# A change to a kernel

A Trainium2 kernel in raw Bass. Each change is traced through the code before it is run; then its result is given, and at the end why.

## The inputs

From the reference program:

~~~python
D_MODEL = 1024
BATCH = 1
SEQ = 512
DEPTH = 1
HEAD_DIM = 64
FOX_HEADS = 8
NSA_HEADS = 8
NSA_KV_GROUPS = 2
NSA_REP = NSA_HEADS // NSA_KV_GROUPS
CMP_BLOCK = 32
CMP_STRIDE = 16
CMP_HIDDEN = 256
SLC_BLOCK = 64
SLC_TOPK = 16
WINDOW = 512
Q_BLOCK = 128
REL_BUCKETS = 32
REL_MAX_DIST = 128
D_FF = 4 * D_MODEL
RMS_EPS = 1e-6
NEG_INF = -1e30
FORCED_SCORE = 1e4
SCALE = HEAD_DIM ** -0.5
FOX_W = FOX_HEADS * HEAD_DIM
NSA_W = NSA_HEADS * HEAD_DIM
KV_W = NSA_KV_GROUPS * HEAD_DIM
IN_SPLITS = (FOX_W, FOX_W, FOX_W, FOX_HEADS,
             NSA_W, KV_W, KV_W, KV_W, KV_W, KV_W, KV_W, 3 * NSA_HEADS,
             D_MODEL, D_MODEL)
IN_WIDTH = sum(IN_SPLITS)
N_META = 16
BLOCK = 128
PAD = BLOCK - N_META
WINDOW_2 = 128
A_HEADS = 8
A_KV_HEADS = 2
A_HEAD_DIM = 64
B_HEADS = 8
B_HEAD_DIM = 64
B_Q_RANK = 256
B_KV_RANK = 128
IDX_HEADS = 4
IDX_DIM = 64
TOPK_MAX = 256
N_BUCKETS = 32
MAX_DISTANCE = 128
TOTAL_HEADS = A_HEADS + B_HEADS
EPS = 1e-6
NEG = -1e30
def setup_inputs(seed=0):
    out = dict(first_inputs(seed))
    for name, value in second_inputs(seed + 1).items():
        if name != "x":
            out[name + "_2"] = value
    return out
def setup_inputs(seed=0):
    import zlib
    import numpy as np
    out = dict(_drawn_inputs(seed))
    spreads = {}
    factors = {'cmp_pe_k': 4.62,
     'b_gates_2': 8.0,
     'q_norm_g_2': 8.0,
     'kv_norm_g_2': 4.542,
     'idx_k_ln_g_2': 4.916,
     'idx_k_ln_b_2': 8.0,
     'sinks_2': 29.869,
     'rel_bias_2': 2.739,
     'ffn_norm_g_2': 3.489}
    for name, (base, spread) in spreads.items():
        noise = np.random.default_rng([zlib.crc32(name.encode()), seed]).standard_normal(out[name].shape)
        drawn = base * np.exp(spread * noise) if base else spread * noise
        out[name] = jnp.asarray(drawn.astype(out[name].dtype))
    for name, factor in factors.items():
        out[name] = (out[name] * factor).astype(out[name].dtype)
    return out
~~~

## The kernel

This version passes the check below. Parts that the changes do not touch are left out, as marked.

~~~python
from contextlib import ExitStack
import numpy as np
import concourse.bass as bass
from concourse import mybir
F = mybir.dt.float32
R = mybir.dt.float32r
BF = mybir.dt.bfloat16
ALU = mybir.AluOpType
ACT = mybir.ActivationFunctionType
AX = mybir.AxisListType
T = 512
NM = 16
TM = T + NM
D = 1024
H = 8
# ... lines 16 to 21 left out
NREP = -3e38
EPS = 1e-6
NOH = 1024
NR_ = 672
# ... lines 26 to 59 left out
def C(fn, *args, **kw):
    return lambda: fn(*args, **kw)
def build(nc, d, out):
    tiles = tile_list()
    with ExitStack() as ctx:
        def sb(name, shape, dt=F):
            return ctx.enter_context(nc.sbuf_tensor(name, shape, dt))
        def sem(name):
            return ctx.enter_context(nc.semaphore(name))
        nds = [0]
        class Queue:
            def __init__(self, name, eng):
                self.eng, self.sem, self.n, self.q, self.seen = eng, sem(name), 0, [], {}
            def wait(self, *toks):
                for tok in toks:
                    if tok is None:
                        continue
                    if isinstance(tok, list):
                        self.wait(*tok)
                        continue
                    s, v = tok
                    if self.seen.get(id(s), 0) < v:
                        self.seen[id(s)] = v
                        self.q.append(lambda s=s, v=v: self.eng.wait_ge(s, v))
            def op(self, fn, *toks, inc=True):
                self.wait(*toks)
                if not inc:
                    self.q.append(fn)
                    return None
                self.n += 1
                self.q.append(lambda: fn().then_inc(self.sem, 1))
                return (self.sem, self.n)
            def dma(self, dst, src, ds, *toks):
                self.wait(*toks)
                if ds is None:
                    nds[0] += 1
                    ds = [sem(f"s_dma{nds[0]}"), 0]
                self.q.append(lambda: self.eng.dma_start(dst, src).then_inc(ds[0], 16))
                ds[1] += 16
                return (ds[0], ds[1])
        PE = Queue("s_pe", nc.tensor)
        DV = Queue("s_dv", nc.vector)
        AC = Queue("s_ac", nc.scalar)
        PL = Queue("s_pl", nc.gpsimd)
        SP = Queue("s_sp", nc.sync)
        pe, dv, ac, pl = nc.tensor, nc.vector, nc.scalar, nc.gpsimd
        def dsem(name):
            return [sem(name), 0]
        Ah, Al = sb("Ah", [128, 8, TM], R), sb("Al", [128, 8, TM], R)
        Bh, Bl = sb("Bh", [128, 8, T], R), sb("Bl", [128, 8, T], R)
        WH = [sb(f"WH{i}", [128, 1024], R) for i in range(SPL)]
        WL = [sb(f"WL{i}", [128, 1024], R) for i in range(SPL)]
        WR = [sb(f"WR{i}", [128, 1024]) for i in range(RAW)]
        XT = sb("XT", [128, 8 * TM])
        AR = sb("AR", [128, 20288])
        CTX = sb("CTX", [128, 2 * T])
# ... lines 116 to 127 stand in the diff
        vals = CST[:, 187:191]
        qn = CST[:, 192:194]
        kvn = CST[:, 194:195]
# ... lines 131 to 139 stand in the diff
        loaded, ready = {}, {}
        st = {"dma": 0, "split": 0, "use": 0, "ns": 0}
        def load_tile():
            j = st["dma"]
            if j >= len(tiles):
                return
            st["dma"] += 1
            s, n = j % RAW, tiles[j][2]
            loaded[j] = SP.dma(WR[s][:, 0:n], d["w"][j, :, 0:n], raw_sem[s], raw_free[s])
        for _ in range(RAW):
            load_tile()
        def split_tile():
# ... lines 152 to 155 left out
            name, _, n, split = tiles[j]
# ... lines 157 to 160 left out
            p = st["ns"] % SPL
            st["ns"] += 1
            hi = AC.op(C(ac.copy, WH[p][:, 0:n], WR[s][:, 0:n]), loaded[j], split_free[p])
            lo = DV.op(C(dv.tensor_tensor, WL[p][:, 0:n], WR[s][:, 0:n], WH[p][:, 0:n].bitcast(F), ALU.subtract),
                       hi, loaded[j], split_free[p])
# ... lines 166 to 171 stand in the diff
            st["use"] += 1
            while st["split"] <= j + (SPL - 1 if tiles[j][3] else 0) and st["split"] < len(tiles):
# ... lines 174 to 179 stand in the diff
            if tiles[j][3]:
                split_free[ready[j][1]] = tok
            else:
                raw_free[j % RAW] = tok
                load_tile()
        def mm(o, l, r, start, stop, *toks, inc=False):
            return PE.op(C(pe.matmul, o, l, r, start=start, stop=stop), *toks, inc=inc)
        def feat(name, src, nk, o, *toks, kmap=None, ncol=T, cols=None, om=None, skip0=0):
            j, p = next_tile(name)
            PE.wait(*toks)
            w = cols or (lambda W, k: W[:, k * 128:(k + 1) * 128])
            sh, sl = src
            for k in range(nk):
                PE.wait(kmap[k] if kmap else None)
                a, b = w(WH[p], k), w(WL[p], k)
                s0, e = k == 0, k == nk - 1
                mm(o, a, sh(k, 0, T), s0, False)
                mm(o, a, sl(k, 0, T), False, False)
                last = mm(o, b, sh(k, 0, T), False, e, inc=e)
            if om is not None:
                for k in range(nk):
                    a, b = w(WH[p], k), w(WL[p], k)
                    s0, e = k == 0, k == nk - 1
                    mm(om, a, sh(k, T, TM), s0, False)
                    mm(om, a, sl(k, T, TM), False, False)
                    last = mm(om, b, sh(k, T, TM), False, e, inc=e)
            tile_done(j, last)
# ... lines 207 to 272 stand in the diff
        NQ = AR[:, 8192:10240].rearrange("p (a t) -> p a t", a=4)
        KS = AR[:, 10240:11264].rearrange("p (g t) -> p g t", g=2)
        KW = AR[:, 11264:12288].rearrange("p (g t) -> p g t", g=2)
        V2 = AR[:, 12288:13312].rearrange("p (a t) -> p a t", a=4)
        FG = AR[:, 13312:13440].rearrange("p (a t) -> p a t", a=4)
        BC = AR[:, 13440:14432].rearrange("p (a h n) -> p a h n", a=4, h=H)
        MK = AR[:, 14432:14944]
        EB = [AR[:, 14944 + 528 * i:15472 + 528 * i] for i in range(2)]
        PB = [AR[:, 16000 + 528 * i:16528 + 528 * i] for i in range(2)]
        PTB = [AR[:, 17056 + 640 * i:17696 + 640 * i] for i in range(2)]
        OB = [AR[:, 18336 + 512 * i:18848 + 512 * i] for i in range(2)]
        OT = AR[:, 19360:19872]
        SM = AR[:, 19872:20288]
# ... lines 286 to 316 left out
        def toep(dst, c0, base, width, *toks):
            tk = []
            for a in range(8):
                src = bass.AP(tensor=d["scr"].tensor, offset=c0 * 16 * NR_ + base - 16 * a,
                              ap=[[NR_ - 1, 16], [16 * NR_, H], [1, width]])
                tk.append(PL.dma(dst[16 * a:16 * a + 16, :, :], src, None, *toks))
            return tk
        bf_tok = toep(BFX, 0, 143, T, g_tok, done)
        arena_tok = [done, last, gt, g_tok]
        AC.wait(done)
        DV.wait(done)
        nb = [0]
        def pb():
            nb[0] += 1
            return nb[0] % 2
# ... lines 332 to 340 left out
        def tokmajor(name, widths, n, ks, mt=False, banks=(0, 1, 2, 3), mbank=None):
            k = 0
            for q, cnt in enumerate(ks):
                j, p = next_tile(name)
                for a in range(4):
                    PE.wait(free[banks[a]])
                    for kk in range(cnt):
                        kx = k + kk
                        PE.wait(hk[kx])
# ... lines 350 to 355 left out
                if mt:
                    PE.wait(free[mbank])
                    for kk in range(cnt):
                        kx = k + kk
                        PE.wait(hk[kx])
# ... lines 361 to 378 left out
        LF = OB[0][0:8, :]
        LT = OB[1][0:8, :]
# ... lines 381 to 383 left out
        t1 = DV.op(C(dv.tensor_scalar, LF, bank(4)[0:8, :], bfor, None, ALU.add), last, arena_tok)
        free[4] = t1
        t2 = DV.op(C(dv.scalar_tensor_tensor, out=LT, in0=LF, scalar=-1.0, in1=LF, op0=ALU.mult, op1=ALU.max), t1)
        t3 = AC.op(C(ac.activation, LT, LT, ACT.Exp, scale=-1.0), t2)
        t3 = AC.op(C(ac.activation, LT, LT, ACT.Ln, bias=1.0), t3)
        t4 = DV.op(C(dv.scalar_tensor_tensor, out=LF, in0=LF, scalar=0.0, in1=LT, op0=ALU.min,
                                                   op1=ALU.subtract), t3)
        t4 = DV.op(C(dv.memset, LT, 1.0), t4)
        ct_tok = DV.op(C(dv.tensor_tensor_scan, CTX[0:8, 0:T], LT, LF, 0.0, ALU.mult, ALU.add), t4)
        cn_tok = DV.op(C(dv.tensor_scalar, CTX[0:8, T:2 * T], CTX[0:8, 0:T], -1.0, None, ALU.mult), ct_tok)
        t1 = AC.op(C(ac.activation, GT, FG[:, :, 8:32].rearrange("p a (h b) -> p a h b", h=H), ACT.Tanh,
                                         scale=0.5), fg_tok)
# ... lines 396 to 401 left out
        for i in range(2):
            b = pb()
            t = feat("kv", hA, 8, bank(b), free[b])
            X = XKV[i]
# ... lines 406 to 413 left out
        for i, X in ((0, KS), (1, KW)):
# ... lines 415 to 429 left out
        UU = OT
        for i, name in ((0, "w1k"), (1, "w1v")):
            PE.wait([free[b] for b in (2, 3, 4, 5)], ks_tok[1], kv_all, c2_tok)
# ... lines 433 to 498 left out
        def group(qT, kTf, bias, blocks, Vf, extra, toks, vtoks, done):
# ... lines 500 to 505 left out
            for h in range(H):
                u = {}
                def scores(h=h, u=u):
# ... lines 509 to 512 left out
                    PE.wait([free[2], free[3]] if wide else free[b], toks)
# ... lines 514 to 531 left out
                def turn(h=h, u=u):
# ... lines 533 to 536 left out
                    PE.wait([free[4], free[5]] if big else free[b], u["x"])
# ... lines 538 to 550 left out
                    c0, c1 = 128 * first, 128 * nslot
# ... lines 552 to 556 left out
                def values(h=h, u=u):
                    PE.wait(u["tk"], vtoks, free[ob] if h == 0 else None)
                    o = bank(ob)[:, 64 * h:64 * h + 64]
                    for m, (c, w) in enumerate(blocks):
                        pv = mm(o, u["pt"][0:w, 128 * m:128 * m + 128], Vf(h, m), m == 0, m == nslot - 1,
                                inc=m == nslot - 1)
# ... lines 563 to 568 left out
        def finish(pv, x, ob, gs, o, mult, toks, first=True, tmp=None):
            t = DV.op(C(dv.reciprocal, rcp[gs], rsm[gs]), x)
            if mult is not None:
                t = DV.op(C(dv.tensor_tensor, rcp[gs], rcp[gs], mult, ALU.mult), t, toks)
            dst = o if first else tmp
            t = DV.op(C(dv.tensor_tensor,
                dst.rearrange("p (h d) -> p h d", h=H), bank(ob).rearrange("p (h d) -> p h d", h=H),
                rcp[gs][:, :].rearrange("p (h u) -> p h u", u=1).to_broadcast([128, H, HD]), ALU.mult), t, pv, toks)
            free[ob] = t
            gfree[gs] = t
            if not first:
                t = DV.op(C(dv.tensor_tensor, o, o, tmp, ALU.add), t)
            return t
        def to_B(o, qt, k0, tok, b):
# ... lines 583 to 585 left out
            hi = Bh[:, k0:k0 + 4, 128 * qt:128 * qt + 128]
            lo = Bl[:, k0:k0 + 4, 128 * qt:128 * qt + 128]
            src = bank(b).rearrange("p (a c) -> p a c", a=4)
# ... lines 589 to 592 left out
        b_tok = []
# ... lines 594 to 597 left out
        for qt in range(4):
# ... lines 599 to 603 left out
            def done(pv, x, ob, gs, qt=qt):
# ... lines 605 to 616 left out
        ON = [FQ[:, 2, :], FQ[:, 3, :], FK[:, 0, :], FK[:, 1, :]]
        alld_tok = [(PE.sem, PE.n), (DV.sem, DV.n)]
        onf = [None] * 4
        for qt in range(4):
# ... lines 621 to 626 left out
            PE.wait(free[2], free[3], kc_tok, nq_tok)
            for h in range(H):
                last = mm(bank(2 + h % 2)[:, 31 * (h // 2):31 * (h // 2) + 31], nqh(h)[:, q0:q0 + 128],
                          kcT[64 * (h % 2):64 * (h % 2) + 64, 31 * (h // 4):31 * (h // 4) + 31], True, True,
                          inc=h == H - 1)
# ... lines 632 to 645 left out
            PE.wait(free[4], free[5], x)
# ... lines 647 to 654 left out
            PE.wait(tk, vc_tok, free[ob])
# ... lines 656 to 662 left out
        for qt in range(4):
            q0 = 128 * qt
            for br, KX, v0 in ((1, KS, 0), (2, KW, 128)):
                def done(pv, x, ob, gs, qt=qt, br=br):
                    onf[qt] = t = finish(pv, x, ob, gs, ON[qt], GT[:, qt, :, br], [onf[qt], gate_tok], first=False,
                                         tmp=OT2[br - 1])
                    def turn_out():
                        _, bt = to_B(ON[qt], qt, 4, t, qt % 2)
                        b_tok.append(bt)
                    if br == 2:
                        later.append([3, turn_out])
                group(lambda h, q0=q0: nqh(h)[:, q0:q0 + 128],
                      lambda h, a, b, KX=KX: KX[64 * (h % 2):64 * (h % 2) + 64, h // 4, a:b],
                      lambda h, q0=q0: BFX[:, h, 384 - q0:512], [(128 * m, 128) for m in range(qt + 1)],
# ... lines 677 to 683 stand in the diff
            gf, tf = [None] * 4, [None] * 4
            mt = []
            ga, gb, br, wo, bg = names
            for i in range(8):
                tt = []
                for w, nm in ((0, ga), (1, gb)):
# ... lines 690 to 692 left out
                    if bg is None:
                        t1 = AC.op(C(ac.activation, G[sl], bank(b), ACT.Tanh, scale=0.5), t, gf[sl])
# ... lines 695 to 698 left out
                    t2 = PL.op(C(pl.tensor_scalar, G[sl], G[sl], 0.5, 0.5, ALU.mult, ALU.add), t1)
# ... lines 700 to 702 left out
                PE.wait(free[bb[0]], free[bb[1]], bt)
# ... lines 704 to 718 left out
                t = DV.op(C(dv.tensor_tensor, M[:, i, :], T1[s0], T1[s0 + 1], ALU.add),
                          tf[s0], tf[s0 + 1])
                tf[s0] = tf[s0 + 1] = t
                mt.append(t)
            pe_done = last
            km = {}
            for k in range(8):
                km[k] = split_to(Ah[:, k, 0:T], Al[:, k, 0:T], M[:, k, :], mt[k], pe_done)
            xt = []
# ... lines 728 to 745 stand in the diff
                b = pb()
                t = feat("f1", hA, 8, bank(b), free[b], kmap=hk if q == 0 else None)
                sl = 2 * (i % 4)
                free[b] = t1 = AC.op(C(ac.activation, RT[sl], bank(b), ACT.Relu), t, rf[sl])
                t2 = DV.op(C(dv.tensor_tensor, RT[sl + 1], RT[sl], RT[sl], ALU.mult), t1, rf[sl + 1])
                rf[sl] = t2
                km[i] = split_to(Bh[:, i, :], Bl[:, i, :], RT[sl + 1], t2, pe_b)
                rf[sl + 1] = km[i]
# ... lines 754 to 775 stand in the diff
        def v3(o, a, n):
            return AR[:, o:o + a * n].rearrange("p (a t) -> p a t", a=a)
        AQ = v3(0, 4, 512)
        QB = v3(2048, 4, 512)
        KB = v3(4096, 4, TM)
        VB = v3(6208, 4, 512)
        VBm = AR[0:NM, 8256:8768]
        BA = v3(8768, 8, 256)
        AK = v3(10816, 2, TM)
        AV = v3(11872, 4, 128)
        AVm = AR[0:NM, 12384:12512]
        IQ = v3(12512, 2, 512)
        IK = AR[:, 13536:14064]
        SCo = [14064, 14208, 14480, 14880]
        SCw = [144, 272, 400, 528]
        SMK = AR[:, 14064 + 1344:14064 + 1344 + 672].bitcast(BF)
        so = [0, 144, 416, 816]
        base = 14064 + 1344 + 672
        EB = [AR[:, base + 528 * i:base + 528 * i + 528] for i in range(2)]
        PB = [AR[:, base + 1056 + 528 * i:base + 1056 + 528 * i + 528] for i in range(2)]
        PTB = [AR[:, base + 2112 + 640 * i:base + 2112 + 640 * i + 640] for i in range(2)]
        OB = [AR[:, base + 3392:base + 3904], CTX[:, 0:512]]
        OT = CTX[:, 512:1024]
        SM = AR[:, base + 3904:20288]
        nmx = [SM[:, 8 * i:8 * i + 8] for i in range(4)]
        rsm = [SM[:, 32 + 8 * i:40 + 8 * i] for i in range(4)]
        rcp = [SM[:, 64 + 8 * i:72 + 8 * i] for i in range(4)]
# ... lines 803 to 859 stand in the diff
        n_ = [0]
        for qt in (3, 2, 1, 0):
            w = SCw[qt]
            S = AR[:, SCo[qt]:SCo[qt] + w]
            tk = None
            for h in range(4):
# ... lines 866 to 868 left out
                PE.wait(free[b], free[b + 1], iq_tok, ik_tok)
                hb = 64 * (h % 2)
                for c0, c1 in ([(0, w)] if w <= T else [(0, T), (T, w)]):
# ... lines 872 to 876 left out
                if h == 0:
                    tk = DV.op(C(dv.scalar_tensor_tensor, out=S[:, w - 144:w], in0=rl[s][:, w - 144:w],
                                 scalar=IW[:, qt, 0:1], in1=CS2[:, 128:272], op0=ALU.mult, op1=ALU.add),
                               t1, iw_tok, c2_tok)
                    if w > 144:
                        tk = DV.op(C(dv.tensor_scalar, S[:, 0:w - 144], rl[s][:, 0:w - 144], IW[:, qt, 0:1], None,
                                     ALU.mult), t1)
                else:
                    tk = DV.op(C(dv.scalar_tensor_tensor,
                        out=S, in0=rl[s][:, 0:w], scalar=IW[:, qt, h:h + 1], in1=S,
# ... lines 887 to 892 stand in the diff
        t1 = DV.op(C(dv.tensor_copy, ckr[:, 0:T], bank(b)), t)
        free[b] = t1
        t1 = DV.op(C(dv.tensor_copy, ckr[:, T:TM], bank(4)[:, 0:NM]), t)
        free[4] = t1
        bqr = VB[:, 0:2, :]
        for i in range(2):
# ... lines 899 to 921 stand in the diff
        t2 = DV.op(C(dv.tensor_copy, AK[64:128, 1, NM:TM], bank(b)[64:128, :]), t)
        free[b] = t2
# ... lines 924 to 934 stand in the diff
            PE.wait(free[b], bq2[0], bq2[1])
            for k in range(2):
                a, c = WH[p][:, 512 * k + 128 * i:512 * k + 128 * i + 128], WL[p][:, 512 * k + 128 * i:512 * k + 128 * i + 128]
                mm(bank(b), a, Bh[:, k, :], k == 0, False)
                mm(bank(b), a, Bl[:, k, :], False, False)
                last = mm(bank(b), c, Bh[:, k, :], False, k == 1, inc=k == 1)
            free[b] = qb_tok = evac(QB[:, i, :], bank(b), 0.125, last, eng=AC)
# ... lines 942 to 945 left out
        PE.wait(ck2[0])
        for i in range(4):
            b = pb()
            a, c = WH[p][:, 128 * i:128 * i + 128], WL[p][:, 128 * i:128 * i + 128]
            for o, x0, x1, bb in ((bank(b), 0, T, b), (bank(4)[:, 0:NM], T, TM, 4)):
                PE.wait(free[bb])
# ... lines 952 to 956 left out
        for a in range(5):
            b = pb()
            np_ = 128 if a < 4 else NM
            c0 = 128 * a if a < 4 else T
            wa, wb = WH[p][:, 512:1024], WL[p][:, 512:1024]
            PE.wait(free[b])
            mm(bank(b)[0:np_, :], ckh[:, c0:c0 + np_], wa, True, False)
            mm(bank(b)[0:np_, :], ckl[:, c0:c0 + np_], wa, False, False)
            last = mm(bank(b)[0:np_, :], ckh[:, c0:c0 + np_], wb, False, True, inc=True)
            free[b] = vb_tok = evac(VB[:, a, :] if a < 4 else VBm, bank(b)[0:np_, :], 1.0, last)
        tile_done(j, last)
        ckb_tok = last
        al_tok = [(e.sem, e.n) for e in (PE, DV, AC)]
        efree = [al_tok, al_tok]
        pfree = [al_tok, al_tok]
        ptfree = [al_tok, al_tok]
        gfree = [None] * 4
        obf = [al_tok, al_tok]
        aqh, qbh = NH_(AQ), NH_(QB)
# ... lines 976 to 992 stand in the diff
                                                               ALU.is_gt, ALU.mult), rounds[qt])
        for qt in range(4):
            q0 = 128 * qt
            kst = 0 if qt == 0 else q0 - 112
            if qt == 0:
                blocks = [(0, NM), (NM, 128)]
# ... lines 999 to 1005 left out
            def done(pv, x, ob, gs, qt=qt):
# ... lines 1007 to 1026 left out
        for qt in range(4):
# ... lines 1028 to 1030 left out
            def ext2(h, c0, c1, qt=qt):
                return [(IDB[:, :], SMK[:, so[qt] + c0:so[qt] + c1])]
            def done(pv, x, ob, gs, qt=qt):
                O = OB[qt % 2]
                t = finish(pv, x, ob, gs, O, None, obf[qt % 2])
                def turn_out():
                    obf[qt % 2], bt = to_B(O, qt, 4, t, qt % 2)
                    b_tok.append(bt)
                later.append([3, turn_out])
            group(lambda h, q0=q0: qbh(h)[:, q0:q0 + 128], lambda h, a, b: kbh(h)[:, a:b],
                  lambda h, q0=q0: BBX[:, h, 384 - q0:TM], blocks,
# ... lines 1042 to 1054 stand in the diff
                b = 2 * (i % 2)
                tg = feat("fg", hA, 8, bank(b), free[b], kmap=hk if ci == 0 else None)
                tu = feat("fu", hA, 8, bank(b + 1), free[b + 1])
                sl = 2 * (i % 4)
                t1 = AC.op(C(ac.activation, RT[sl], bank(b), ACT.Tanh, scale=0.5), tg, rf[sl])
                t2 = DV.op(C(dv.scalar_tensor_tensor,
                    out=RT[sl], in0=RT[sl], scalar=1.0, in1=bank(b), op0=ALU.add, op1=ALU.mult), t1, tg)
                free[b] = t2
                t3 = DV.op(C(dv.scalar_tensor_tensor,
                    out=RT[sl + 1], in0=RT[sl], scalar=0.5, in1=bank(b + 1), op0=ALU.mult, op1=ALU.mult),
                    t2, tu, rf[sl + 1])
                free[b + 1] = rf[sl] = t3
                km[i] = split_to(Bh[:, i, :], Bl[:, i, :], RT[sl + 1], t3, pe_b)
                rf[sl + 1] = km[i]
# ... lines 1069 to 1082 stand in the diff
            for q, reg in ((SP, block.sync), (PE, block.tensor), (DV, block.vector), (AC, block.scalar),
                           (PL, block.gpsimd)):
                def run(e, q=q):
                    for fn in q.q:
                        fn()
                reg(run)
def columns(w, c0, n=128):
    k = w.shape[0] // 128
    return w[:, c0:c0 + n].reshape(k, 128, n).transpose(1, 0, 2).reshape(128, k * n)
def rows(w, k0, nk):
# ... lines 1093 to 1104 left out
def layout(a):
# ... lines 1106 to 1115 left out
    for j, (name, i, n, _) in enumerate(tiles):
        if name in col:
            w, c0 = col[name]
# ... lines 1119 to 1168 left out
    cs2 = np.zeros((128, 296), np.float32)
# ... lines 1170 to 1183 left out
def kernel(**inputs):
# ... lines 1185 to 1189 left out
    d["scr"] = nc.dram_tensor("scr_tmp", (24, 16, NR_), F, kind="Internal").ap()
    d["x2"] = nc.dram_tensor("x2_tmp", (128, 8, T), F, kind="Internal").ap()
# ... lines 1192 to 1196 left out
~~~

## The check

Each version is built for the chip and then run in the instruction-level simulator with its race detector on. The run must end, and the outputs must be finite and agree with the reference within bounds. A version can fail by a data race, a semaphore race, a deadlock, NaN or inf, wrong values, a read of memory that it has not written, or a refusal by the build. The simulator fills memory that was never written with NaN and refuses most reads of bytes that still belong to an earlier tile.

## Change 1, to the kernel above

~~~diff
--- before.py
+++ after.py
@@ -116,12 +116,13 @@
         CS2 = sb("CS2", [128, 416])
         CST = sb("CST", [128, 196])
         ONE = sb("ONE", [128, 1])
+        NS = sb("NS", [128, 24])
         IDB = sb("IDB", [128, 128], BF)
         PSA = ctx.enter_context(nc.psum_tensor("PSA", [128, 8, 512], F))
         PSF = PSA[:, :, :].rearrange("p b c -> p (b c)")
         def bank(i):
             return PSA[:, i, :]
-        ident, ones = CST[:, 0:128], ONE[:, 0:1].to_broadcast([128, 128])
+        ident = CST[:, 0:128]
         gv = [CST[:, 128 + 8 * i:136 + 8 * i] for i in range(6)]
         one_h = CST[0:8, 178:186]
         bfor = CST[0:8, 186:187]
@@ -131,9 +132,10 @@
         c_tok = SP.dma(CST[:, :], d["cst"], None)
         c2_tok = PL.dma(CS2[:, 0:416], d["cs1"], None)
         one_tok = DV.op(C(dv.memset, ONE[:, :], 1.0))
+        idb_tok = DV.op(C(dv.memset, NS[:, :], 1.0))
         idb_tok = DV.op(C(dv.tensor_copy, IDB[:, :], ident), c_tok)
         x3 = XT[:, :].rearrange("p (k t) -> p k t", k=8)
-        x_tok = SP.dma(x3[:, :, 0:T], d["xT"], None)
+        x_tok = [SP.dma(x3[:, 2 * k:2 * k + 2, 0:T], d["xT"][:, 2 * k:2 * k + 2, :], None) for k in range(4)]
         raw_sem = [dsem(f"s_raw{i}") for i in range(RAW)]
         raw_free = [None] * RAW
         split_free = [None] * SPL
@@ -166,6 +168,10 @@
             raw_free[s] = [hi, lo]
             ready[j] = ([hi, lo], p, None)
             load_tile()
+        idle_dv = []
+        def run_idle(n):
+            for _ in range(min(n, len(idle_dv))):
+                idle_dv.pop(0)()
         def next_tile(name):
             j = st["use"]
             assert tiles[j][0] == name, (tiles[j], name)
@@ -174,6 +180,7 @@
                 if st["split"] > j and not (tiles[st["split"]][3] and tiles[j][3]):
                     break
                 split_tile()
+            run_idle(10)
             PE.wait(ready[j][0])
             return j, ready[j][1]
         def tile_done(j, tok):
@@ -207,66 +214,106 @@
             return last
         hA = (lambda k, a, b: Ah[:, k, a:b], lambda k, a, b: Al[:, k, a:b])
         hB = (lambda k, a, b: Bh[:, k, a:b], lambda k, a, b: Bl[:, k, a:b])
-        def barrier():
-            toks = [(e.sem, e.n) for e in (PE, DV, AC, PL) if e.n]
-            for e in (PE, DV, AC, PL):
-                e.wait(*toks)
-            return toks
+        def queued():
+            return [(e.sem, e.n) for e in (PE, DV, AC, PL) if e.n]
         free = [None] * 8
-        def rms(X, nk, width, n, gcol, put, xtok, tmp, b0, b1, dst=None):
-            sq = [tmp[:, 0:TM], tmp[:, TM:2 * TM]]
-            sqf = [None, None]
-            st_tok = None
-            for k in range(nk):
-                a = AC.op(C(ac.activation, sq[k % 2][:, 0:width], X(k), ACT.Square),
-                          xtok(k), sqf[k % 2])
-                last = mm(bank(b0)[:, 0:min(width, T)], ones, sq[k % 2][:, 0:min(width, T)], k == 0, k == nk - 1,
-                          a, free[b0], one_tok, inc=True)
+        class Norm:
+            def __init__(self, X, nk, width, n, gcol, put, tmp, b0, b1, dst=None, held=None):
+                self.X, self.nk, self.width, self.n, self.gcol, self.put = X, nk, width, n, gcol, put
+                self.tmp, self.b0, self.b1, self.dst = tmp, b0, b1, dst
+                self.acc = [tmp[:, 0:TM], tmp[:, TM:2 * TM]]
+                self.sq = [tmp[:, 2 * TM:3 * TM], tmp[:, 3 * TM:4 * TM]]
+                self.hb = [tmp[:, 4 * TM:5 * TM], tmp[:, 5 * TM:6 * TM]]
+                self.held = held if held is not None else {}
+                self.sqf, self.at, self.xt = [None, None], [None, None], {}
+            def stat(self, k, *toks):
+                W, s = slice(0, self.width), k % 2
+                self.xt[k] = list(toks)
+                dst = self.acc[k] if k < 2 else self.sq[s][:, W]
+                dst = dst[:, W] if k < 2 else dst
+                a = AC.op(C(ac.activation, dst, self.X(k), ACT.Square), *toks,
+                          self.sqf[s] if k >= 2 else self.held.get("acc"))
+                if k >= 2:
+                    q, e = (PL, pl) if s == 0 else (DV, dv)
+                    a = q.op(C(e.tensor_tensor, self.acc[s][:, W], self.acc[s][:, W], self.sq[s][:, W], ALU.add), a,
+                             self.at[s])
+                    self.sqf[s] = a
+                self.at[s] = a
+            def finish(self):
+                self.sums()
+                return self.scale()
+            def sums(self):
+                width, b0 = self.width, self.b0
+                na = (width + 127) // 128
+                PE.wait(self.at[0], self.at[1], free[b0], one_tok, idb_tok)
+                for a in range(na):
+                    c0, c1 = 128 * a, min(128 * a + 128, width)
+                    m = min(self.nk, 2)
+                    for i in range(m):
+                        last = mm(bank(b0)[0:c1 - c0, a:a + 1], self.acc[i][:, c0:c1], ONE[:, 0:1], i == 0, i == m - 1,
+                                  inc=True)
+                self.held["acc"] = last
+                v, r, u = NS[:, 0:na], NS[:, 8:8 + na], NS[:, 16:16 + na]
+                pieces = [(slice(0, 128), slice(0, width // 128))]
+                if width % 128:
+                    pieces.append((slice(0, width % 128), slice(na - 1, na)))
+                t = self.held.get("ns")
+                for ps, cs in pieces:
+                    t = DV.op(C(dv.tensor_scalar, v[ps, cs], bank(b0)[ps, cs], 1.0 / self.n, EPS, ALU.mult, ALU.add),
+                              last, t)
+                free[b0] = t
+                t1 = AC.op(C(ac.activation, r, v, ACT.Ln), t)
+                t1 = AC.op(C(ac.activation, r, r, ACT.Exp, scale=-0.5), t1)
+                t2 = DV.op(C(dv.tensor_tensor, u, r, r, ALU.mult), t1)
+                t2 = DV.op(C(dv.scalar_tensor_tensor, out=u, in0=u, scalar=-0.5, in1=v, op0=ALU.mult, op1=ALU.mult), t2)
+                t2 = DV.op(C(dv.scalar_tensor_tensor, out=r, in0=u, scalar=1.5, in1=r, op0=ALU.add, op1=ALU.mult), t2)
+                self.t2, self.r, self.na = t2, r, na
+            def scale(self):
+                width, b0, b1, t2, r, na = self.width, self.b0, self.b1, self.t2, self.r, self.na
+                PE.wait(t2, free[b0], free[b1] if width > T else None, c_tok)
+                for a in range(na):
+                    n = min(128, width - 128 * a)
+                    o = bank(b0)[:, 128 * a:128 * a + n] if a < 4 else bank(b1)[:, 0:n]
+                    last = mm(o, r[0:n, a:a + 1].to_broadcast([n, 128]), ident[0:n, 0:n], True, True, inc=True)
+                self.held["ns"] = last
                 if width > T:
-                    last = mm(bank(b1)[:, 0:width - T], ones, sq[k % 2][:, T:width], k == 0, k == nk - 1,
-                              free[b1], inc=True)
-                sqf[k % 2] = last
-            v, r, u = tmp[:, 2 * TM:3 * TM], tmp[:, 3 * TM:4 * TM], tmp[:, 4 * TM:5 * TM]
-            pieces = [(b0, 0, min(width, T))] + ([(b1, T, width)] if width > T else [])
-            for b, lo, hi in pieces:
-                st_tok = DV.op(C(dv.tensor_scalar,
-                    v[:, lo:hi], bank(b)[:, 0:hi - lo], 1.0 / n, EPS, ALU.mult, ALU.add), last)
-                free[b] = st_tok
-            W = slice(0, width)
-            t1 = AC.op(C(ac.activation, r[:, W], v[:, W], ACT.Ln), st_tok)
-            t1 = AC.op(C(ac.activation, r[:, W], r[:, W], ACT.Exp, scale=-0.5), t1)
-            t2 = DV.op(C(dv.tensor_tensor, u[:, W], r[:, W], r[:, W], ALU.mult), t1)
-            t2 = DV.op(C(dv.scalar_tensor_tensor, out=u[:, W], in0=u[:, W], scalar=-0.5, in1=v[:, W],
-                                                       op0=ALU.mult, op1=ALU.mult), t2)
-            t2 = DV.op(C(dv.scalar_tensor_tensor, out=r[:, W], in0=u[:, W], scalar=1.5, in1=r[:, W],
-                                                       op0=ALU.add, op1=ALU.mult), t2)
-            hb = [tmp[:, 5 * TM:6 * TM], tmp[:, 6 * TM:7 * TM]]
-            hf = [None, None]
-            for k in range(nk):
-                t = DV.op(C(dv.scalar_tensor_tensor,
-                    out=dst(k) if dst else hb[k % 2][:, W], in0=X(k), scalar=gcol[:, k:k + 1], in1=r[:, W],
-                    op0=ALU.mult, op1=ALU.mult), t2, hf[k % 2], c_tok, xtok(k))
-                hf[k % 2] = put(k, hb[k % 2][:, W], t)
-            return hf
+                    assert b1 == b0 + 1
+                RB = PSF[:, b0 * 512:b0 * 512 + width]
+                W = slice(0, width)
+                hf = self.held.setdefault("hf", [None, None])
+                for k in range(self.nk):
+                    t = DV.op(C(dv.scalar_tensor_tensor, out=self.dst(k) if self.dst else self.hb[k % 2][:, W],
+                                in0=self.X(k), scalar=self.gcol[:, k:k + 1], in1=RB, op0=ALU.mult, op1=ALU.mult),
+                              last, hf[k % 2] if not self.dst else None, self.xt[k])
+                    h = self.put(k, self.hb[k % 2][:, W], t)
+                    if not self.dst:
+                        hf[k % 2] = h
+                free[b0] = t
+                if width > T:
+                    free[b1] = t
+                return h
         def split_to(hi, lo, src, tok, *toks):
             a = AC.op(C(ac.copy, hi, src), tok, *toks)
             b = DV.op(C(dv.tensor_tensor, lo, src, hi.bitcast(F), ALU.subtract), a)
             return [a, b]
         hk = {}
-        def norm_to_A(width, gcol, xtok, *waits):
-            AC.wait(*waits)
-            DV.wait(*waits)
+        def put_A(width):
             def put(k, src, t):
                 hk[k] = split_to(Ah[:, k, 0:width], Al[:, k, 0:width], src, t)
                 return hk[k]
-            tmp = AR[:, 0:7 * TM]
-            rms(lambda k: x3[:, k, 0:width], 8, width, float(D), gcol, put, xtok, tmp, 0, 1)
-            return [hk[7][0], hk[7][1]]
+            return put
+        NT = AR[:, 8192:8192 + 6 * TM]
+        held = {}
+        def norm_to_A(width, gcol):
+            return Norm(lambda k: x3[:, k, 0:width], 8, width, float(D), gcol, put_A(width), NT, 0, 1, held=held)
         def evac(o, i, scale, tok, *toks, eng=None):
             if eng is AC:
                 return AC.op(C(ac.activation, o, i, ACT.Copy, scale=scale), tok, *toks)
             return DV.op(C(dv.tensor_scalar, o, i, scale, None, ALU.mult), tok, *toks)
-        done = norm_to_A(T, gv[0], lambda k: [x_tok, c_tok])
+        nrm = norm_to_A(T, gv[0])
+        for k in range(8):
+            nrm.stat(k, x_tok[k // 2])
+        done = nrm.finish()
         FQ, FK = AR[:, 0:2048].rearrange("p (a t) -> p a t", a=4), AR[:, 2048:4096].rearrange("p (a t) -> p a t", a=4)
         FV = AR[:, 4096:6144].rearrange("p (a t) -> p a t", a=4)
         XKV = [AR[:, 6144 + 1024 * i:7168 + 1024 * i].rearrange("p (g t) -> p g t", g=2) for i in range(2)]
@@ -677,7 +724,7 @@
                       lambda h, m, v0=v0: V2[:, m, v0 + 64 * (h // 4):v0 + 64 * (h // 4) + 64], None,
                       [nq_tok, ks_tok[0], ks_tok[1]], [v2_tok], done)
         flush()
-        def merge(names, brsrc, xtok, bt):
+        def merge(names, brsrc, xtok, bt, nrm):
             M = AR[:, 0:4096].rearrange("p (k t) -> p k t", k=8)
             G = [AR[:, 4096 + 512 * i:4608 + 512 * i] for i in range(4)]
             T1 = [AR[:, 6144 + 512 * i:6656 + 512 * i] for i in range(4)]
@@ -728,18 +775,29 @@
             for i in range(8):
                 b = pb()
                 t = feat(wo, hA, 8, bank(b), free[b], kmap=km if i == 0 else None)
+                if i:
+                    nrm.stat(i - 1, xt[i - 1])
                 free[b] = t1 = DV.op(C(dv.tensor_tensor, x3[:, i, 0:T], bank(b), x3[:, i, 0:T], ALU.add),
                                      t, xtok)
                 xt.append(t1)
+            nrm.stat(7, xt[7])
+            nrm.finish()
             return xt
-        toks = barrier()
+        toks = queued()
         x_tok = PL.dma(x3[:, :, 0:T], d["xT"], None, toks)
-        xt = merge(("ga", "gb", "br", "wo", None), hB, x_tok, b_tok)
-        toks = barrier()
-        norm_to_A(T, gv[1], lambda k: [xt[k]], toks)
+        meta_tok = PL.dma(x3[:, :, T:TM], d["meta"], None)
+        c2_tok = PL.dma(CS2[:, 0:296], d["cs2"], None)
+        xt = merge(("ga", "gb", "br", "wo", None), hB, x_tok, b_tok, norm_to_A(T, gv[1]))
         RT = [AR[:, 4096 + 512 * i:4608 + 512 * i] for i in range(8)]
         rf = [None] * 8
         pe_b = None
+        nx = norm_to_A(TM, gv[2])
+        def put_x(k, src, t):
+            xt[k] = t
+            nx.stat(k, t, meta_tok)
+            return t
+        nrm = Norm(lambda k: x3[:, k, 0:T], 8, T, float(D), gv[5], put_x, NT, 0, 1, dst=lambda k: x3[:, k, 0:T],
+                   held=held)
         for q in range(4):
             km = {}
             for i in range(8):
@@ -754,22 +812,16 @@
             for i in range(8):
                 b = pb()
                 t = feat("f2", hB, 8, bank(b), free[b], kmap=km if i == 0 else None)
+                if q == 3 and i:
+                    nrm.stat(i - 1, xt[i - 1])
                 free[b] = xt[i] = DV.op(C(dv.tensor_tensor, x3[:, i, 0:T], bank(b), x3[:, i, 0:T],
                                                                           ALU.add), t)
             pe_b = t
-        toks = barrier()
-        nx = rms(lambda k: x3[:, k, 0:T], 8, T, float(D), gv[5], lambda k, src, t: t, lambda k: [xt[k]],
-                 AR[:, 0:7 * TM], 0, 1, dst=lambda k: x3[:, k, 0:T])
-        xt = [nx[1]] * 8
-        if d.get("x1") is not None:
-            dbg = PL.dma(d["x1"], x3[:, :, 0:T], None, xt)
-            DV.wait(dbg)
-        toks = barrier()
-        c2_tok = PL.dma(CS2[:, 0:296], d["cs2"], None, toks)
+        nrm.stat(7, xt[7])
+        nrm.finish()
         bg_tok = DV.op(C(dv.tensor_scalar, CS2[:, 280:296], CS2[:, 280:296], 0.5, None, ALU.mult), c2_tok)
-        meta_tok = PL.dma(x3[:, :, T:TM], d["meta"], None, toks)
-        x2_tok = PL.dma(d["x2"], x3[:, :, 0:T], None, xt)
-        hend = norm_to_A(TM, gv[2], lambda k: [xt[k], meta_tok], toks)
+        x2_tok = PL.dma(d["x2"], x3[:, :, 0:T], None, list(xt))
+        hend = nx.finish()
         kc0 = dict(hk)
         DV.wait(hend)
         AC.wait(hend)
@@ -803,57 +855,50 @@
         IW = SM[:, 96:112].rearrange("p (a t) -> p a t", a=4)
         mx8 = [SM[:, 112 + 8 * i:120 + 8 * i] for i in range(4)]
         BBX = XT[:, :].rearrange("p (h t) -> p h t", h=H)
-        ba_tok = toep(BA, 8, 399, 256, toks, hend)
+        ba_tok = toep(BA, 8, 399, 256, hend)
         bb_tok = toep(BBX, 16, 127, TM, hend, x2_tok)
         t = tokmajor("ik", None, 196, (5, 3), mt=True, mbank=4)
-        IN_ = OB[0]
-        ikn = [EB[0][:, 128 * i:128 * i + 128] for i in range(4)] + [EB[1][:, 0:128]]
-        st6 = SM[:, 144:144 + 30].rearrange("p (a s) -> p a s", a=5)
-        mv = SM[:, 176:186].rearrange("p (a s) -> p a s", a=5)
-        rs = SM[:, 186:196].rearrange("p (a s) -> p a s", a=5)
-        PE.wait(t)
-        for a in range(5):
-            b, np_ = a, (128 if a < 4 else NM)
-            B = bank(b)
-            if a < 4:
-                t1 = DV.op(C(dv.tensor_copy, AV[:, a, :], B[:, 0:128]), t)
-                t1 = DV.op(C(dv.tensor_scalar, IW[:, a, :], B[:, 192:196], 0.0625, None, ALU.mult), t)
-            else:
-                t1 = DV.op(C(dv.tensor_copy, AVm, B[0:NM, 0:128]), t)
-            av_tok = iw_tok = t1
-            x_ = ikn[a][0:np_, 64:128]
-            t1 = DV.op(C(dv.tensor_copy, x_, B[0:np_, 128:192]), t)
-            free[b] = t1
-            m = mv[0:np_, a, :]
-            r_ = rs[0:np_, a, :]
-            c_ = ikn[a][0:np_, 0:64]
-            t2 = DV.op(C(dv.tensor_reduce, m[:, 0:1], x_, AX.X, ALU.add), t1)
-            t2 = DV.op(C(dv.tensor_scalar, m[:, 0:1], m[:, 0:1], -1.0 / 64, None, ALU.mult), t2)
-            t2 = DV.op(C(dv.tensor_scalar, x_, x_, m[:, 0:1], None, ALU.add), t2)
-            t2 = AC.op(C(ac.activation, c_, x_, ACT.Square, accum_out=m[:, 1:2]), t2)
-            t2 = DV.op(C(dv.tensor_scalar, m[:, 1:2], m[:, 1:2], 1.0 / 64, EPS, ALU.mult, ALU.add), t2)
-            t3 = AC.op(C(ac.activation, r_[:, 0:1], m[:, 1:2], ACT.Ln), t2)
-            t3 = AC.op(C(ac.activation, r_[:, 0:1], r_[:, 0:1], ACT.Exp, scale=-0.5), t3)
-            t3 = DV.op(C(dv.tensor_tensor, r_[:, 1:2], r_[:, 0:1], r_[:, 0:1], ALU.mult), t3)
-            t3 = DV.op(C(dv.scalar_tensor_tensor, out=r_[:, 1:2], in0=r_[:, 1:2], scalar=-0.5,
-                                                                  in1=m[:, 1:2], op0=ALU.mult, op1=ALU.mult), t3)
-            t3 = DV.op(C(dv.scalar_tensor_tensor, out=r_[:, 0:1], in0=r_[:, 1:2], scalar=1.5,
-                                                                  in1=r_[:, 0:1], op0=ALU.add, op1=ALU.mult), t3)
-            t4 = DV.op(C(dv.scalar_tensor_tensor,
-                out=x_, in0=x_, scalar=r_[:, 0:1], in1=CS2[0:np_, 0:64], op0=ALU.mult, op1=ALU.mult), t3, c2_tok)
-            t4 = DV.op(C(dv.tensor_tensor, x_, x_, CS2[0:np_, 64:128], ALU.add), t4)
-            t4 = DV.op(C(dv.tensor_copy, c_, x_), t4)
-            last = PE.op(C(pe.transpose,
-                bank(5)[:, 128 * (a % 4):128 * (a % 4) + np_] if a < 4 else bank(6)[:, 0:NM],
-                ikn[a][0:np_, :], ident[0:np_, 0:np_]), t4, free[5], free[6])
-        ik_tok = DV.op(C(dv.tensor_copy, IK[:, NM:TM], bank(5)), last)
-        free[5] = ik_tok
-        ik_tok = DV.op(C(dv.tensor_copy, IK[:, 0:NM], bank(6)[:, 0:NM]), last)
-        free[6] = ik_tok
+        LN = AR[:, base:base + 640].rearrange("p (a d) -> p a d", a=5)
+        mv, mq = SM[:, 144:149], SM[:, 152:157]
+        r1_, r2_ = SM[:, 160:165], SM[:, 168:173]
+        x_, c_ = LN[:, :, 64:128], LN[:, :, 0:64]
+        def wide5(v):
+            return v.rearrange("p (a u) -> p a u", u=1).to_broadcast([128, 5, 64])
+        t0 = DV.op(C(dv.memset, LN[:, 4, :], 0.0), queued())
+        t1 = DV.op(C(dv.tensor_copy, LN[:, 0:4, 64:128], PSA[:, 0:4, 128:192]), t)
+        t1 = DV.op(C(dv.tensor_copy, LN[0:NM, 4, 64:128], PSA[0:NM, 4, 128:192]), t, t0)
+        a1 = AC.op(C(ac.copy, AV[:, :, :], PSA[:, 0:4, 0:128]), t)
+        av_tok = AC.op(C(ac.copy, AVm, PSA[0:NM, 4, 0:128]), t)
+        iw_tok = DV.op(C(dv.tensor_scalar, IW[:, :, :], PSA[:, 0:4, 192:196], 0.0625, None, ALU.mult), t)
+        for b in range(5):
+            free[b] = [iw_tok, av_tok]
+        t2 = DV.op(C(dv.tensor_reduce, mv, x_, AX.X, ALU.add), t1)
+        t2 = DV.op(C(dv.tensor_scalar, mv, mv, -1.0 / 64, None, ALU.mult), t2)
+        t2 = DV.op(C(dv.tensor_tensor, x_, x_, wide5(mv), ALU.add), t2)
+        t3 = DV.op(C(dv.tensor_tensor, c_, x_, x_, ALU.mult), t2)
+        t3 = DV.op(C(dv.tensor_reduce, mq, c_, AX.X, ALU.add), t3)
+        t3 = DV.op(C(dv.tensor_scalar, mq, mq, 1.0 / 64, EPS, ALU.mult, ALU.add), t3)
+        t3 = AC.op(C(ac.activation, r1_, mq, ACT.Ln), t3)
+        t3 = AC.op(C(ac.activation, r1_, r1_, ACT.Exp, scale=-0.5), t3)
+        t3 = DV.op(C(dv.tensor_tensor, r2_, r1_, r1_, ALU.mult), t3)
+        t3 = DV.op(C(dv.scalar_tensor_tensor, out=r2_, in0=r2_, scalar=-0.5, in1=mq, op0=ALU.mult, op1=ALU.mult), t3)
+        t3 = DV.op(C(dv.scalar_tensor_tensor, out=r1_, in0=r2_, scalar=1.5, in1=r1_, op0=ALU.add, op1=ALU.mult), t3)
+        t4 = DV.op(C(dv.tensor_tensor, x_, x_, wide5(r1_), ALU.mult), t3)
+        for c0, op in ((0, ALU.mult), (64, ALU.add)):
+            t4 = DV.op(C(dv.tensor_tensor, x_, x_, CS2[:, c0:c0 + 64].rearrange("p (u d) -> p u d", u=1).to_broadcast(
+                [128, 5, 64]), op), t4, c2_tok)
+        ln_tok = DV.op(C(dv.tensor_copy, c_, x_), t4)
         for i in range(2):
-            b = pb()
+            b = 5 + i
             t = feat("iq", hA, 8, bank(b), free[b])
             free[b] = iq_tok = evac(IQ[:, i, :], bank(b), 1.0, t, eng=AC)
+        PE.wait(ln_tok, free[0], free[1])
+        for a in range(5):
+            np_ = 128 if a < 4 else NM
+            last = PE.op(C(pe.transpose, PSF[:, 128 * a:128 * a + np_], LN[0:np_, a, :], ident[0:np_, 0:np_]))
+        ik_tok = DV.op(C(dv.tensor_copy, IK[:, NM:TM], bank(0)), last)
+        ik_tok = DV.op(C(dv.tensor_copy, IK[:, 0:NM], bank(1)[:, 0:NM]), last)
+        free[0] = free[1] = ik_tok
         sc_tok = [None] * 4
         rl = [PB[0], PB[1]]
         rlf = [None, None]
@@ -887,6 +932,17 @@
                         op0=ALU.mult, op1=ALU.add), t1, tk)
                 rlf[s] = tk
             sc_tok[qt] = tk
+        rounds = {qt: sc_tok[qt] for qt in range(4)}
+        def topk_max(qt):
+            S = AR[:, SCo[qt]:SCo[qt] + SCw[qt]]
+            rounds[qt] = DV.op(C(dv.max, mx8[qt], S), rounds[qt])
+        def topk_drop(qt):
+            S = AR[:, SCo[qt]:SCo[qt] + SCw[qt]]
+            rounds[qt] = DV.op(C(dv.match_replace, S, mx8[qt], S, NREP), rounds[qt])
+        for _ in range(16):
+            for fn in (topk_max, topk_drop):
+                for qt in (3, 2, 1, 0):
+                    idle_dv.append(lambda fn=fn, qt=qt: fn(qt))
         b = pb()
         t = feat("bkv", hA, 8, bank(b), free[b], free[4], om=bank(4)[:, 0:NM])
         ckr = PTB[0][:, 0:TM]
@@ -899,23 +955,20 @@
             b = pb()
             t = feat("bq", hA, 8, bank(b), free[b])
             free[b] = bq_tok = DV.op(C(dv.tensor_copy, bqr[:, i, :], bank(b)), t)
-        tmpn = AR[:, 0:7 * TM]
+        tmpn = AR[:, 0:6 * TM]
         ck2 = {}
         def put_ck(k, src, tt):
             ck2[0] = split_to(Bh[:, 2:4, :].rearrange("p a t -> p (a t)")[:, 0:TM],
                               Bl[:, 2:4, :].rearrange("p a t -> p (a t)")[:, 0:TM], src, tt)
             return ck2[0]
-        r1 = rms(lambda k: ckr, 1, TM, 128.0, kvn, put_ck, lambda k: [t1], tmpn, 0, 1)
-        PE.wait(r1)
-        AC.wait(ck2[0])
-        DV.wait(ck2[0])
+        nk_ = Norm(lambda k: ckr, 1, TM, 128.0, kvn, put_ck, tmpn, 6, 7, held=held)
+        nk_.stat(0, t1)
+        nk_.sums()
         bq2 = {}
         def put_bq(k, src, tt):
             bq2[k] = split_to(Bh[:, k, :], Bl[:, k, :], src, tt)
             return bq2[k]
-        rms(lambda k: bqr[:, k, :], 2, T, 256.0, qn, put_bq, lambda k: [bq_tok], tmpn, 0, 1)
-        AC.wait(bq2[1])
-        DV.wait(bq2[1])
+        nq_ = Norm(lambda k: bqr[:, k, :], 2, T, 256.0, qn, put_bq, tmpn, 6, 7, held=held)
         b = pb()
         t = feat("ak", hA, 8, bank(b), free[b], free[4], om=bank(4)[:, 0:NM])
         t1 = DV.op(C(dv.tensor_copy, AK[0:64, 0, NM:TM], bank(b)[0:64, :]), t)
@@ -924,11 +977,17 @@
         t1 = DV.op(C(dv.tensor_copy, AK[0:64, 0, 0:NM], bank(4)[0:64, 0:NM]), t)
         t2 = DV.op(C(dv.tensor_copy, AK[64:128, 1, 0:NM], bank(4)[64:128, 0:NM]), t)
         free[4] = t2
+        nk_.scale()
+        nq_.stat(0, bq_tok)
+        nq_.stat(1, bq_tok)
+        nq_.sums()
         ak_tok = [t2, PL.dma(AK[64:128, 0, :], AK[0:64, 0, :], None, t1), PL.dma(AK[0:64, 1, :], AK[64:128, 1, :], None, t2)]
         for i in range(4):
             b = pb()
             t = feat("aq", hA, 8, bank(b), free[b])
-            free[b] = aq_tok = evac(AQ[:, i, :], bank(b), 0.125, t, bq2[1], eng=AC)
+            if i == 0:
+                nq_.scale()
+            free[b] = aq_tok = evac(AQ[:, i, :], bank(b), 0.125, t, bq2[1], ck2[0], eng=AC)
         j, p = next_tile("uq")
         for i in range(4):
             b = pb()
@@ -976,17 +1035,7 @@
         kbh = NH_(KB)
         b_tok = []
         DV.wait(ba_tok, bb_tok)
-        rounds = {qt: sc_tok[qt] for qt in range(4)}
-        def topk_round(last):
-            for qt in (3, 2, 1, 0):
-                S = AR[:, SCo[qt]:SCo[qt] + SCw[qt]]
-                t1 = DV.op(C(dv.max, mx8[qt], S), rounds[qt])
-                rounds[qt] = t1
-            for qt in (3, 2, 1, 0):
-                S = AR[:, SCo[qt]:SCo[qt] + SCw[qt]]
-                rounds[qt] = DV.op(C(dv.match_replace, S, mx8[qt], S, NREP), rounds[qt])
-        for i in range(16):
-            topk_round(i == 15)
+        run_idle(len(idle_dv))
         for qt in range(4):
             S = AR[:, SCo[qt]:SCo[qt] + SCw[qt]]
             sm_tok = DV.op(C(dv.tensor_scalar, SMK[:, so[qt]:so[qt] + SCw[qt]], S, -2e38, NEG,
@@ -1042,13 +1091,15 @@
                   lambda h, m: VBm[:, 64 * h:64 * h + 64] if m == 0 else VB[:, m - 1, 64 * h:64 * h + 64],
                   ext2, [qb_tok, kb_tok, sm_tok, bb_tok, idb_tok], [vb_tok], done)
         flush()
-        toks = barrier()
+        toks = queued()
         x_tok = PL.dma(x3[:, :, 0:T], d["x2"], None, toks, x2_tok)
-        xt = merge(("ga2", "gb2", "br2", "wo2", CS2[:, 280:296]), hB, x_tok, b_tok)
-        toks = barrier()
-        norm_to_A(T, gv[3], lambda k: [xt[k]], toks)
+        xt = merge(("ga2", "gb2", "br2", "wo2", CS2[:, 280:296]), hB, x_tok, b_tok, norm_to_A(T, gv[3]))
         rf = [None] * 8
         pe_b = None
+        def put_out(k, src, t):
+            return (SP, PL)[k % 2].dma(out[k, :, :], src, outs[k % 2], t)
+        outs = [dsem("s_out0"), dsem("s_out1")]
+        nrm = Norm(lambda k: x3[:, k, 0:T], 8, T, float(D), gv[4], put_out, NT, 0, 1, held=held)
         for ci, n in enumerate(SIZES2):
             km = {}
             for i in range(n):
@@ -1069,14 +1120,13 @@
             for i in range(8):
                 b = pb()
                 t = feat("fd", hB, n, bank(b), free[b], kmap=km if i == 0 else None)
+                if ci == 2 and i:
+                    nrm.stat(i - 1, xt[i - 1])
                 free[b] = xt[i] = DV.op(C(dv.tensor_tensor, x3[:, i, 0:T], bank(b), x3[:, i, 0:T],
                                                                           ALU.add), t)
             pe_b = t
-        toks = barrier()
-        def put_out(k, src, t):
-            return PL.dma(out[k, :, :], src, outs[k % 2], t)
-        outs = [dsem("s_out0"), dsem("s_out1")]
-        rms(lambda k: x3[:, k, 0:T], 8, T, float(D), gv[4], put_out, lambda k: [xt[k]], AR[:, 0:7 * TM], 0, 1)
+        nrm.stat(7, xt[7])
+        nrm.finish()
         PL.wait((outs[0][0], outs[0][1]), (outs[1][0], outs[1][1]))
         assert st["use"] == len(tiles)
         with nc.Block() as block:
~~~

### Trace

1. Hunks in order.
- NS [128,24] is added; `ones` goes; NS is memset to 1; x arrives by four DMAs.
- `idle_dv`/`run_idle` are added, with ten closures per `next_tile`.
- `rms` becomes `Norm` (stat, sums, scale) with shared `held`. `barrier` becomes `queued`, which adds no engine waits. The scratch moves to NT = AR 8192..11360.
- merge takes `nrm`. Meta and cs2 load early. gv[5] and gv[2] are chained through `put_x`.
- The indexer layer norm is batched in LN = AR 16080..16720, with banks 0 to 4; iq uses banks 5 and 6.
- The top-k work becomes 128 closures.
- nk_ and nq_ use banks 6 and 7 and AR 0..3168.
- The output DMAs alternate between SP and PL.

2. First norm. `x_tok[k // 2]` gives 0,0,1,1,2,2,3,3, which matches slices `2 * k:2 * k + 2`. Stats 0 and 1 write acc[0] and acc[1]. Stat 2 squares into sq[0], and PL adds it after `a` and `self.at[0]`. Stat 3 does the same on DV, and stat 7 ends on DV. Stat 4 overwrites sq[0] after `self.sqf[0]`, PL's token. `PE.wait(self.at[0], self.at[1], ...)` covers both accumulators.

3. `sums` shapes. With width 528, na=5. lhsT is acc[:, c0:c1], rhs is ONE [128,1], and the output is [128,1] in column a, then [16,1] for a=4. Does a start on column 1 destroy column 0? A `first_mm` write clears bits and not data, and column 0's two matmuls are already finished. The values stay.

4. NS for a=4. DV writes v[0:16,4]; Ln then reads all 128 rows of column 4. Rows 16..127 hold the memset's 1.0. `idb_tok` is reassigned, but the later DV token follows the memset on a strict FIFO, and PE waits for it. No NaN arises.

5. `scale`. lhsT = r[0:n,a] broadcast to [n,128] and rhs = ident[0:n,0:n] give out[m,j] = r[j]. Token 128a+j sits in NS row j, column a, as `sums` placed it. For a=4 the target is bank(b1)[:,0:16], and `RB` = PSF[:, b0*512 : +528] joins the banks. The DV operation has one PSUM input (RB), the legal number. `free[b0]` is the last DV reader.

6. Are NS and acc protected between norms? `held["ns"]` is PE's last read of r, and the first v write of the next norm waits for it. `held["acc"]` is the last matmul on acc, and stats 0 and 1 wait for it. A new Norm has `sqf` None, so could stat 2 overwrite sq[0] before PL's old read? In `put_x` it waits for t, DV after PE `last`, after `at[0]`, which is that PL add. In other norms, the later PE work that x depends on gives the same chain.

7. Chained norms. `nrm` writes x3[:,k] in place, then `nx.stat(k, t, meta_tok)` squares 528 columns. x3[:,k,T:TM] comes from meta_tok. The PL meta and cs2 DMAs are issued after PL has waited for `toks`, so old XT and CS2 readers are finished. nrm's RB and r are unaffected by nx stats, which touch only acc and sq. `x2_tok` waits for `list(xt)`, all replaced by scaled tokens.

8. Removed barriers, merge 1. G (4096..6144) is written by AC after t, a PE token; FV readers are PE matmuls, and the Trainium skill's tensor engine page states that MATMULs complete in program order. M covers ON; its transposes precede b_tok, which `PE.wait(..., bt)` takes before the br matmuls. NT covers old NQ, KS and KW; stats wait for xt, which waits for x_tok behind `queued()`. Merge 2 repeats this with BA and AK.

9. Ah writes in `nrm.finish` follow `last` in scale, a PE token after every wo matmul reading Ah. The next RT writes wait for f1 or fg matmuls, which wait for hk, after xt and after the old T1 reads. BA and BBX wait for hend: the final split, with earlier hb reads in FIFO order. These waits replace the four-engine ones.

10. Layer norm batch. `t0` zeros LN[:,4,:] after `queued()`; the [0:NM] copy waits for t0. Rows 16..127 give variance 0 plus EPS, which is finite. mv and mq are [128,5]. SM is 20288-19984 = 304 wide and the highest index is 173. mx8 ends at 144, just before mv.

11. PSUM there: DV copies PSA[:,0:4,128:192] after `t` while AC copies PSA[:,0:4,0:128] after the same `t`. Does anything order the two reads? Neither token is a wait of the other. The Trainium skill's PSUM page says that reads by two engines on one bank and quadrant collide on the chip. The bytes are disjoint and both are reads, so it is no memory race in the usual sense; whether the simulator's detector counts it is not shown. This remains open as a risk. Afterwards `free[b] = [iw_tok, av_tok]` covers DV and AC reads.

12. Transposes fill PSF 0..512 and 512..528 after ln_tok, free[0] and free[1]; IK takes bank 0 for NM.. and bank 1 for 0..NM. The mapping is unchanged.

13. Idle top-k. 16·2·4 = 128 closures are made. bkv, two bq, ak, four aq, uq and the next tile take about 100; `run_idle(len(idle_dv))` drains the rest before SMK is made. Each waits for `rounds[qt]`, an earlier DV token, so no cycle forms. S (14064..15408) and mx8 meet none of PTB, acc or hb. Sixteen rounds remain per qt, with max before replace.

14. nk_ and nq_. nk_.sums leaves r in NS; nk_.scale runs before nq_.sums, which waits for `held["ns"]`. hb is AR 2112..3168, inside QB; QB evacuations follow uq matmuls that wait for bq2[0] and bq2[1]. AQ[:,0] overlaps acc[0], and its evacuation waits for bq2[1] and ck2[0]. ckr in PTB[0] and bqr in VB stay unwritten until their scales have run.

15. Outputs. outs[0] belongs to SP for even k and outs[1] to PL for odd k. hb[0] is rewritten after `hf[0]`, so one DMA per semaphore is in flight and 16, 32, 48, 64 are unambiguous. PL waits for both finals.

16. First-phase bias code is left out; it might use AR 8192..11360 while NT is live. The printed lines do not decide it. NS adds 96 bytes; SPL and RAW are unseen, so no total can be formed.

17. Weighing: no printed dependency is missing. The riskiest new access is the paired DV and AC read of banks 0..3, for which no line gives an order; a byte-based detector would accept it. The riskiest scratch reuse, nx's acc over nrm's, is closed by `self.held.get("acc")`. The forecast is a pass, with a bank conflict or hidden overlap as the main alternative.

Verdict before the run: it passes the check (chance of passing: 69 in 100).

### Result

The version failed with a data race.

~~~text
PsumBankConflict: PSUM bank conflict (core 0): DVE READ(PSA) and the earlier Activation READ(PSA) both use PSUM bank 0, partitions 0-31, and nothing orders them: the earlier instruction is Activation instruction #457 and engine DVE is only synchronized with Activation instructions through #456.
Prior Instruction I-13455 : ACT TensorCopy wait:S[s_pe]>=539 out=[dt.float32@AR_set+11872:[[20288, 128], [1, 512]]] in=[dt.float32@PSA_set:[[4096, 128], [512, 4], [1, 128]]]  update:S[s_ac]++1
Current Instruction I-10910 : DVE TensorCopy out=[dt.float32@AR_set+16144:[[20288, 128], [128, 4], [1, 64]]] in=[dt.float32@PSA_set+128:[[4096, 128], [512, 4], [1, 64]]]  update:S[s_dv]++1
~~~

## Trying a fix

Step 11 found this pair: DVE I-10910 copies PSA columns 128:192 into `LN`, while ACT I-13455 copies columns 0:128 into `AV`. The `AVm` and `IW` reads repeat the slip. Ordering both AC copies behind the last DV read closes every pairing.

~~~diff
--- before.py
+++ after.py
@@ -868,7 +868,7 @@
         t1 = DV.op(C(dv.tensor_copy, LN[:, 0:4, 64:128], PSA[:, 0:4, 128:192]), t)
         t1 = DV.op(C(dv.tensor_copy, LN[0:NM, 4, 64:128], PSA[0:NM, 4, 128:192]), t, t0)
-        a1 = AC.op(C(ac.copy, AV[:, :, :], PSA[:, 0:4, 0:128]), t)
-        av_tok = AC.op(C(ac.copy, AVm, PSA[0:NM, 4, 0:128]), t)
         iw_tok = DV.op(C(dv.tensor_scalar, IW[:, :, :], PSA[:, 0:4, 192:196], 0.0625, None, ALU.mult), t)
+        a1 = AC.op(C(ac.copy, AV[:, :, :], PSA[:, 0:4, 0:128]), t, iw_tok)
+        av_tok = AC.op(C(ac.copy, AVm, PSA[0:NM, 4, 0:128]), t, iw_tok)
         for b in range(5):
             free[b] = [iw_tok, av_tok]
~~~

`iw_tok` is the last of the three DV reads in queue order, so its count covers both copies into `LN` as well. DV waits for AC only later, at `Ln`, which AC reaches after the two copies, so no cycle forms. `free[0]` to `free[4]` still name both last readers. No space changes. The main risk is a later race or a wrong value, hidden until now, in the top-k closures or the reused scratch. Chance of passing: 77 in 100.

The patched version passed the check.

The pass confirms that ordering both AC copies behind `iw_tok` is enough for the check; it does not confirm behaviour on a chip, where the patched version was not run. The patch cures the fault. It gives up the overlap of AC and DV reads on different banks. "DV waits for AC only later" is false: `lo` in `split_tile` already waits for earlier AC work, its `hi`, without making a cycle. The later wait that DV makes is for the `Exp` that follows `Ln`.

## Why change 1 failed

The deciding rule is on the Trainium skill's page on PSUM: two engines may not use one bank and quadrant at once, reads and disjoint columns included. On a chip, overlapping reads there end with status 1004 and mostly wrong data. Before the change, every read of banks 0 to 4 in the layer norm's loop was a `DV.op`, so one engine's strict FIFO kept them apart; the AC work in that loop read SBUF.

The trace in hindsight. Step 11 found the exact pair and its missing order, cited the collision on the chip, and left it open as a risk whether the simulator's detector counts it. Step 17 discounted that risk on the ground that "a byte-based detector would accept it"; the simulator checks the order per bank and partitions.

Step 17 also said "no printed dependency is missing", which contradicts step 11's "Neither token is a wait of the other". The last argument of each call, `t`, showed the gap before the run.

A small slip: in step 10 the highest index that the layer norm batch uses in SM is 172, since 173 is the exclusive end of `SM[:, 168:173]`.

To carry over. When a change lets any two of TensorE, ScalarE and VectorE access one PSUM bank in the same 32-partition quadrant, check that a token orders the two accesses. Disjoint columns and read-only access do not excuse its absence.
